# A change to a kernel

A Trainium2 kernel in raw Bass. Each change is traced through the code before it is run; then its result is given, and at the end why.

## The inputs

From the reference program:

~~~python
D_MODEL = 1024
BATCH = 1
SEQ = 512
DEPTH = 2
N_MIXERS = 2
RMS_EPS = 1e-6
L2_EPS = 1e-6
GDN_HEADS = 8
GDN_DK = 128
GDN_DV = 128
GDN_CONV = 4
GDN_CHUNK = 64
GDN_QK_WIDTH = GDN_HEADS * GDN_DK
GDN_V_WIDTH = GDN_HEADS * GDN_DV
GDN_IN_WIDTH = 2 * GDN_QK_WIDTH + 2 * GDN_V_WIDTH + 2 * GDN_HEADS
DIL_GROUPS = ((128, 1), (512, 4), (2048, 16))
N_DIL_GROUPS = 3
DIL_HEADS_PER_GROUP = 8
DIL_HEAD_DIM = 64
DIL_TOTAL_HEADS = N_DIL_GROUPS * DIL_HEADS_PER_GROUP
DIL_IN_WIDTH = 3 * DIL_TOTAL_HEADS * DIL_HEAD_DIM
DIL_OUT_WIDTH = DIL_HEADS_PER_GROUP * DIL_HEAD_DIM
ALIBI_MAX_BIAS = 8.0
FFN_HIDDEN = -(-8 * D_MODEL // (3 * 256)) * 256
GRID_W = 64
CTX_LEN = 256
HEAD_DIM = 64
NA_HEADS = 6
NA_WIN_R = 8
NA_WIN_C = 16
SG_GROUPS = 4
SG_CHUNK = 128
GQA_Q_HEADS = 6
GQA_KV_HEADS = 2
Q_BLOCK = 128
ROPE_THETA = 10000.0
D_A = NA_HEADS * HEAD_DIM
D_B = SG_GROUPS * HEAD_DIM
D_C = GQA_Q_HEADS * HEAD_DIM
D_MIX = D_A + D_B + D_C
D_KV_C = GQA_KV_HEADS * HEAD_DIM
N_MOD = 6
def setup_inputs(seed=0):
    out = dict(first_inputs(seed))
    for name, value in second_inputs(seed + 1).items():
        if name != "x":
            out[name + "_2"] = value
    return out
def setup_inputs(seed=0):
    import zlib
    import numpy as np
    out = dict(_drawn_inputs(seed))
    spreads = {}
    factors = {'norm_mix': 4.924,
     'norm_ffn': 4.906,
     'gdn_norm_w': 8.0,
     'dil_q_norm': 8.0,
     'dil_k_norm': 8.0,
     'b_mod_2': 3.411,
     'rpb_2': 40.598,
     'b_s_2': 31.312,
     'g_sgu_2': 31.084,
     'g_q_2': 8.0,
     'g_k_2': 8.0,
     'g_out_2': 8.0}
    for name, (base, spread) in spreads.items():
        noise = np.random.default_rng([zlib.crc32(name.encode()), seed]).standard_normal(out[name].shape)
        drawn = base * np.exp(spread * noise) if base else spread * noise
        out[name] = jnp.asarray(drawn.astype(out[name].dtype))
    for name, factor in factors.items():
        out[name] = (out[name] * factor).astype(out[name].dtype)
    return out
~~~

## The kernel

This version passes the check below. Parts that the changes do not touch are left out, as marked.

~~~python
from contextlib import ExitStack
from functools import partial
import itertools
import numpy as np
import concourse.bass as bass
from concourse import mybir
F32 = mybir.dt.float32
F32R = mybir.dt.float32r
ALU = mybir.AluOpType
ACT = mybir.ActivationFunctionType
AX = mybir.AxisListType.X
M, A_, SUB = ALU.mult, ALU.add, ALU.subtract
S, LC, D = 512, 256, 1024
# ... lines 14 to 18 left out
UN = 37392
# ... lines 20 to 23 left out
K_ID, K_ONE, K_BONE, K_EPS, K_SEL, K_SUM, K_RES = 0, 128, 256, 384, 389, 391, 398
# ... lines 25 to 93 left out
    def at(self, *name):
        if self.counting and name not in self.stands:
            return None, 0
        return self.stands[name]
# ... lines 98 to 100 left out
    def done(self, *name):
        self.n += 16
        self.book.stands[name] = (self.sem, self.n)
        return self.sem, 16
# ... lines 105 to 111 left out
    def done(self, *name):
        self.n += 1
        self.book.note(name, self.sem, self.n)
        return self.sem, 1
    def mark(self, *name):
        self.book.note(name, self.sem, self.n)
    def wait_ge(self, sem, n):
        if n and self.seen.get(id(sem), 0) < n:
            self.seen[id(sem)] = n
            self.e.wait_ge(sem, n)
class Ring:
# ... lines 123 to 127 left out
        self.i, self.held, self.kept, self.only = 0, [None] * len(self.tiles), set(), None
    def limit(self, *slots):
        self.only = slots or None
# ... lines 131 to 134 left out
    def take(self, *name):
        while self.i % len(self.tiles) in self.kept or self.only and self.i % len(self.tiles) not in self.only:
            self.i += 1
        s = self.i % len(self.tiles)
        self.i += 1
        before, self.held[s] = self.held[s], name
        self.slot[name] = s
        return self.tiles[s], before
    def take_at(self, slots, *name):
        before = [self.held[s] for s in slots]
# ... lines 145 to 221 left out
    def __init__(self, parts, w, values, bias=None, bias_ready=None):
        self.parts, self.w, self.values, self.bias, self.bias_ready = parts, w, values, bias, bias_ready
# ... lines 224 to 234 left out
def build(nc, a, out):
    ctx = ExitStack()
    with ctx:
# ... lines 238 to 248 left out
        KC = sb("KC", [128, K_RES])
# ... lines 250 to 259 left out
        U = nc.alloc_sbuf_tensor_at("U", [128, UN], F32, offset=base)
        H = U[:, 0:4096].rearrange("p (a b) -> p a b", a=8)
        psum = ctx.enter_context(nc.psum_tensor("ps", [128, 4096], F32))[:, :]
        banks = [psum[:, 512 * i:512 * i + 512] for i in range(8)]
        ident = KC[:, K_ID:K_ID + 128]
# ... lines 265 to 280 left out
        at = book.at
# ... lines 282 to 325 left out
        def tp(outs):
            for o, i in outs:
                k = i.shape[0]
                x = pe.e.transpose(o, i, ident[0:k, 0:k])
            return x
        def activate(o, i, fn, **kw):
            if fn in (ACT.Exp, ACT.Ln) and act.table != "log":
                act.e.preload_act_table_set("natural_log_exp_and_others")
                act.table = "log"
            elif fn in (ACT.Silu, ACT.Gelu_apprx_tanh, ACT.Sigmoid):
                act.table = "other"
            return act.e.activation(o, i, fn, **kw)
        def act_square(src, n, *name):
# ... lines 339 to 341 left out
            activate(q[:, 0:n], src, ACT.Square).then_inc(*act.done("square", *name))
# ... lines 343 to 352 left out
        def act_rstd(n, scale, eps, *name):
            rr, before = RR.take(*name)
            act.wait_ge(*at("sum", *name))
# ... lines 356 to 417 left out
        def pe_products(pieces, wh, lead=1, between={}, idle={}):
# ... lines 419 to 422 left out
            for what, p, n, s in steps(pieces, lead):
# ... lines 424 to 439 left out
                group = [p] if not early else head if p is head[-1] else []
# ... lines 441 to 542 left out
            dve.e.tensor_tensor(X[:, n, :], X[:, n, :], ps, A_).then_inc(*dve.done("ps", *name))
# ... lines 544 to 550 left out
        def act_border(tag, total, raw, n):
# ... lines 552 to 555 left out
            else:
                activate(total, X[:, 0, :], ACT.Square).then_inc(*act.done("square", tag, 0))
# ... lines 558 to 630 left out
        def act_ffn_w_in(tag, c, ps=(0, 1)):
# ... lines 632 to 636 left out
        def dve_ffn_w_in(tag, c, ps=(0, 1), final=True):
# ... lines 638 to 959 left out
        def act_unit(tag, c, j, mid, early):
# ... lines 961 to 992 left out
            activate(q[:, HALF[1]], ps, ACT.Silu).then_inc(*act.done("ps", "sum", tag, c, j, "a"))
            hi("t3", "t4", "b22")
        def dve_unit(tag, c, j, take_out, mid, early):
# ... lines 996 to 1015 left out
            dve.e.tensor_tensor(q[:, HALF[0]], q[:, HALF[0]], b, A_).then_inc(*dve.done("ps", "sum", tag, c, j, "b"))
# ... lines 1017 to 1033 left out
            dve.e.tensor_tensor(g[:, HALF[0]], g[:, HALF[0]], c_, A_).then_inc(*dve.done("ps", "sum", tag, c, j, "c"))
# ... lines 1035 to 1222 left out
        def pe_joint_unit(c, j, outs):
            banks = {}
            def product(i, x, first, last):
                w, h = PRODUCTS[i]
                if x not in banks:
                    banks[x] = bank("sum", J, c, j, x)
                    PS.keep("sum", J, c, j, x)
# ... lines 1230 to 1241 left out
                if last:
                    PS.release("sum", J, c, j, x)
# ... lines 1244 to 1447 left out
        def act_joint_unit(c, j, mid):
            n = next_unit(c, j)
            ps = PS.of("sum", J, c, j, "a")[:, 0:384]
# ... lines 1451 to 1476 left out
            activate(Q_J[:, JH[1]], ps, ACT.Silu).then_inc(*act.done("ps", "sum", J, c, j, "a"))
            hi("b22", "t4")
        def dve_joint_outs(c, i0, i1, take_out, after=lambda i, st, m: None):
# ... lines 1480 to 1483 left out
        def dve_joint_unit(c, j, take_out, mid):
            n = next_unit(c, j)
            b, c_, d = (PS.of("sum", J, c, j, x)[:, 0:384] for x in "bcd")
# ... lines 1487 to 1496 left out
            dve.e.tensor_tensor(Q_J[:, JH[0]], Q_J[:, JH[0]], b, A_).then_inc(*dve.done("ps", "sum", J, c, j, "b"))
# ... lines 1498 to 1504 left out
            dve.e.tensor_tensor(U_J[:, JH[1]], U_J[:, JH[1]], c_, A_).then_inc(*dve.done("ps", "sum", J, c, j, "c"))
# ... lines 1506 to 1514 left out
            dve.e.tensor_tensor(U_J[:, JH[0]], U_J[:, JH[0]], d, A_).then_inc(*dve.done("ps", "sum", J, c, j, "d"))
            for x in (("ps", "sum", J, c, j, "d"), ("ps", "sum", J, c, j, "a"), ("silu 1", J, c, j)):
# ... lines 1517 to 1626 left out
        def act_ffn_gate(tag, ns, c, j, s):
            n = ns[s]
            q, before = SQ.take("gate", tag, c, j, s)
# ... lines 1630 to 1637 left out
        def dve_ffn_gate(tag, ns, c, j, s, between=None):
# ... lines 1639 to 1641 left out
            else:
                g, before = TG.take(*name)
# ... lines 1644 to 1737 left out
        def act_ffn1(tag, before, then=None, early=(), mid={}):
# ... lines 1739 to 1743 left out
        def pool_ffn1(tag, before, mid={}, then=None):
# ... lines 1745 to 1753 left out
        def dve_ffn1(tag, before, l, then=None, early=(), mid={}, last=None):
# ... lines 1755 to 1759 left out
        ROW = [view(U[:, NB:NB + 104], (26, 4)), view(U[:, NB + 104:NB + 156], (26, 2))]
        RWF = [view(U[:, NB + 160:NB + 208], (4, 12)), view(U[:, NB + 208:NB + 232], (2, 12))]
        RWR = [view(ru(NB + 160, 48), (4, 12)), view(ru(NB + 208, 24), (2, 12))]
        AK = [U[:, NB + 232 + 8 * s:NB + 240 + 8 * s] for s in range(2)]
        AGB = U[:, NB + 248:NB + 264]
        CS = U[:, NB + 264:NB + 274]
# ... lines 1766 to 1768 left out
        def place(wz, ct, rt, sums=None):
            cbr = [wz + 368, wz + 464]
            z = sums or wz
            return Place(view(U[:, z:z + 256], (8, 32)), view(U[:, wz + 256:wz + 296], (5, 8)),
                         U[:, wz + 296:wz + 301], [view(U[:, wz + 304 + 32 * s:wz + 336 + 32 * s], (8, 4)) for s in range(2)],
                         [view(ru(o, 96), (8, 12)) for o in cbr], [view(U[:, o:o + 96], (8, 12)) for o in cbr],
# ... lines 1775 to 1820 left out
        def dve_norm_weights(N, P):
            J = N.J
            if N.gain is not None:
                dve.wait_ge(*at("norm sums", N.tag))
                dve.e.reduce_sum(P.g5s, P.g5, AX).then_inc(*dve.done("norm sum", N.tag))
# ... lines 1826 to 1829 left out
        def pe_norm_columns(N, P):
            for s in N.streams:
                for i in range(2):
                    ps = bank("columns", N.tag, s, i)
                    pe.wait_ge(*at("norm column", N.tag, s))
                    tp([(ps[0:3 * N.J, k * 128:(k + 1) * 128], P.cbf[s][:, 4 * i + k, 0:3 * N.J]) for k in range(4)]
                       ).then_inc(*pe.done("columns", N.tag, s, i))
            if N.gain is not None:
                ps = bank("consts", N.tag)
                pe.wait_ge(*at("norm sum", N.tag))
# ... lines 1840 to 1857 left out
        def pe_stat(N, P, s, p, square=None):
# ... lines 1859 to 1876 left out
        def act_sums(N, s):
            n = NS2[s]
            rr, before = RR.take("sums", N.tag, s)
# ... lines 1880 to 1894 left out
        def norm_rows(eng, N, s, part):
# ... lines 1896 to 1916 left out
            elif part == 3:
                eng.wait_ge(*at("ps", "sums", N.tag, s))
                eng.wait_ge(*at("consts there", N.tag))
                then(eng.e.tensor_tensor(r[:, R_A:R_A + 3, :], row(R_M).unsqueeze(1).broadcast_to([128, 3, n]),
                                          CS[:, 0:3].unsqueeze(2).broadcast_to([128, 3, n]), M))
# ... lines 1922 to 1924 left out
                then(eng.e.tensor_tensor(row(R_T2), row(R_A), CS[:, 5:6].broadcast_to([128, n]), M))
# ... lines 1926 to 1928 left out
            elif part == 1:
# ... lines 1930 to 1938 left out
                then(eng.e.tensor_tensor(row(R_W), row(R_W), CS[:, 7:8].broadcast_to([128, n]), A_))
                eng.e.tensor_scalar(row(R_V2), row(R_W), 0.0, 1.0, ALU.max, M).then_inc(*eng.done("var", N.tag, s, 1))
                then(eng.e.tensor_tensor(r[:, R_MR:R_U + 1:R_U - R_MR, :], r[:, R_M:R_A + 1:R_A - R_M, :],
                                          row(R_R).unsqueeze(1).broadcast_to([128, 2, n]), M), "row mr", N.tag, s)
                then(eng.e.tensor_scalar(row(R_U), row(R_U), 0.0 - ALPHA, 1.0, M, M))
                eng.e.tensor_tensor(row(R_M2), row(R_U), CS[:, 8:9].broadcast_to([128, n]), A_).then_inc(
                    *eng.done("row m2", N.tag, s))
            else:
                eng.wait_ge(*at("rstd rows", N.tag, s, 1))
                eng.wait_ge(*at("row m2", N.tag, s))
                then(eng.e.tensor_tensor(r[:, R_RR:R_RR + 4, :], r[:, R_R:R_R + 4, :],
                                          row(R_R2).unsqueeze(1).broadcast_to([128, 4, n]), M), "rows", N.tag, s)
# ... lines 1951 to 1968 left out
        def spread(o, s, row, name):
            for b in range(NS2[s] // 128):
                t = pe.e.matmul(o[:, b * 128:(b + 1) * 128], ROW[s][:, row, b:b + 1].broadcast_to([128, 128]), ident,
                                start=True, stop=True)
            t.then_inc(*pe.done(*name))
        def pe_spread(N, s):
# ... lines 1975 to 1979 left out
            tp([(ps[0:3 * J, b * 128:(b + 1) * 128], RWF[s][:, b, 0:3 * J]) for b in range(n // 128)]).then_inc(
                *pe.done("rows turned", N.tag, s))
# ... lines 1982 to 1985 left out
        def act_spread(N, P, s):
            n, J = NS2[s], N.J
            act.wait_ge(*at("rows turned", N.tag, s))
            activate(P.rt[s][0:3 * J, 0:n], PS.of("rows", N.tag, s)[0:3 * J, 0:n], ACT.Copy).then_inc(
                *act.done("ps", "rows", N.tag, s))
        def pe_rank(N, P, s, k, add=False):
# ... lines 1992 to 2001 left out
        def pe_add(N, s, k):
            pe.wait_ge(*at("scaled", N.tag, s, k))
            pe.e.matmul(PS.of("rank", N.tag, s, k)[:, 0:NS2[s]], ident, norm_to(N, s)[:, k, :], start=False, stop=True
# ... lines 2005 to 2047 left out
        def act_residual(N, s):
            for i in range(1 if s else 2):
                rr, before = RR.take("residual", N.tag, s, i)
# ... lines 2051 to 2084 left out
        MIX, MOD_ROW = {}, {}
        def mod_row(l):
            return MOD_ROW[l]
        def wide(job):
            return job.w > 512
        def attn_l(tag, n, e):
            w = step_jobs(tag, n)[0].w
            return (MIX["L"][n % 3] if w <= 512 else MIX["wide L"][n % 2])[:, w * e:w * e + w]
        def attn_p(tag, n):
            return MIX["P"][n % 2] if not step_wide(tag, n) else MIX["wide P"][n % 2]
        def attn_l_chunk(tag, n, c):
            return (MIX["L"][n % 3] if not step_wide(tag, n) else MIX["wide L"][n % 2])[:, 512 * c:512 * c + 512]
        def step_jobs(tag, n):
            return MIX[tag][n].jobs
        def step_wide(tag, n):
            return step_jobs(tag, n)[0].w > 512
        def step_chunks(tag, n):
            return range(2 * step_jobs(tag, n)[0].w // 512)
        def stats(n, e):
            return MIX["stats"][:, 16 * (n % 4) + 8 * e:16 * (n % 4) + 8 * e + 8]
        def both_stats(n, i):
            return MIX["stats"][:, 16 * (n % 4):16 * (n % 4) + 16].rearrange("p (e x) -> p e x", e=2)[:, :, i]
# ... lines 2107 to 2119 left out
        def pe_scores(tag, n):
# ... lines 2121 to 2123 left out
            for i in range(parts):
                for e, job in enumerate(jobs):
                    q, k, off = job.parts[i]
                    t = pe.e.matmul(pss[e][:, off:off + int(np.prod(k.shape[1:]))], q, k, start=True, stop=True)
            t.then_inc(*pe.done("score", tag, n))
        def pe_turned(tag, m, c):
            jobs = step_jobs(tag, m)
            ps = bank(tag, m, "turn", c)
            if m == 0 and c == 0:
                pe_keep_busy((tag, m, "turn", c), 8)
            for e in range(512 * c // jobs[0].w, (512 * c + 511) // jobs[0].w + 1):
                pe.wait_ge(*at("exp", tag, m, e))
            L = attn_l_chunk(tag, m, c)
            tp([(hs4(ps, i), hs4(L, i)) for i in range(4)]).then_inc(*pe.done("turned", tag, m, c))
# ... lines 2138 to 2155 stand in the diff
            for nm in ready:
                pe.wait_ge(*at(*nm))
            for n in range(n_steps + 3):
                chunks = list(step_chunks(tag, n - 2)) if 0 <= n - 2 < n_steps else []
                if n < first_wide(tag):
                    side(n)
                    pe_scores(tag, n)
                    for c in chunks:
                        pe_turned(tag, n - 2, c)
                    if n >= 3:
                        pe_values(tag, n - 3)
                else:
                    if n == first_wide(tag):
# ... lines 2169 to 2184 left out
        def first_wide(tag):
            return min(n for n in range(len(MIX[tag])) if step_wide(tag, n))
        def dve_tops(tag, n):
            jobs = step_jobs(tag, n)
            dve.wait_ge(*at("score", tag, n))
            if jobs[0].bias is None:
                for e, job in enumerate(jobs):
                    ps = (three_banks(tag, n, "score")[:, job.w * e:job.w * e + job.w] if wide(job)
                          else PS.of(tag, n, e, "score")[:, 0:job.w])
                    dve.e.tensor_reduce(stats(n, e)[:, 3:4], ps, AX, ALU.max, negate=True).then_inc(
# ... lines 2195 to 2199 left out
            for e, job in enumerate(jobs):
                halves = lambda z: z.rearrange("p (a b) -> p a b", a=2)
                dve.wait_ge(*at(*job.bias_ready))
                dve.e.tensor_tensor_reduce(halves(attn_l(tag, n, e)), halves(PS.of(tag, n, e, "score")), job.bias, 1.0,
                                           0.0 - 3e38, A_, ALU.max, stats(n, e)[:, 0:1]).then_inc(
                    *dve.done("ps", tag, n, e, "score"))
            dve.wait_ge(*at("ps", tag, n, 1, "score"))
            dve.e.tensor_scalar(both_stats(n, 3), both_stats(n, 0), -1.0, None, M).then_inc(*dve.done("top", tag, n))
        def copied(eng, copy, tag, m, c):
            eng.wait_ge(*at("turned", tag, m, c))
# ... lines 2210 to 2214 left out
        def dve_copies(tag, m, c):
            return c == 1 and (step_wide(tag, m) or m % 2 == 1)
# ... lines 2217 to 2225 left out
        def dve_attention(tag, side):
            n_steps = len(MIX[tag])
            for n in range(n_steps + 3):
                m = n - 2
                if 0 <= m < n_steps and n >= first_wide(tag):
                    dve_copied(tag, m)
                if n >= first_wide(tag):
                    dve_out(tag, n - 3)
                side(n)
                if n < n_steps:
                    dve_tops(tag, n)
                if 0 <= m < n_steps and n < first_wide(tag):
                    dve_copied(tag, m)
# ... lines 2239 to 2245 stand in the diff
        def dve_out(tag, j):
            o, ps, row = MIX[tag][j].out, PS.of(tag, j, "value"), MIX["row"][j % 2]
            dve.wait_ge(*at("value", tag, j))
            if MIX[tag][j].behind:
                dve.wait_ge(*at(*MIX[tag][j].behind))
            if j > 1:
                dve.wait_ge(*at("out", tag, j - 2))
            dve.e.tensor_copy(row, ps[:, 128:256]).then_inc(*dve.done("rden row", tag, j))
            dve.wait_ge(*at("rden row", tag, j))
            x, r = (z if len(o.shape) == 2 else z.rearrange("p (r c) -> p r c", r=8) for z in (ps[:, 0:128], row))
            dve.e.tensor_tensor(o, x, r, M).then_inc(*dve.done("ps", tag, j, "value"))
            dve.mark("out", tag, j)
        def act_exp(tag, n):
            if step_wide(tag, n):
# ... lines 2260 to 2263 left out
            for e, job in enumerate(step_jobs(tag, n)):
                L = attn_l(tag, n, e)
                if wide(job):
                    x = three_banks(tag, n, "score")[:, job.w * e:job.w * e + job.w]
                else:
                    x = PS.of(tag, n, e, "score")[:, 0:job.w] if job.bias is None else L
                activate(L, x, ACT.Exp, bias=stats(n, e)[:, 3:4], accum_out=stats(n, e)[:, 4:5]).then_inc(
                    *act.done("exp", tag, n, e))
                if job.bias is None and not wide(job):
                    act.mark("ps", tag, n, e, "score")
            if wide(job):
                act.mark("ps", tag, n, "score")
        def act_attention(tag, side, behind_exp):
            n_steps = len(MIX[tag])
            for n in range(n_steps + 3):
                side(n)
                chunks = list(step_chunks(tag, n - 2)) if 0 <= n - 2 < n_steps else []
                late = n >= first_wide(tag)
# ... lines 2282 to 2294 left out
        def pe_mod(l, c, half):
# ... lines 2296 to 2309 left out
            tp([(ps[:, j * 128:(j + 1) * 128], mod_row(l)[:, j * 128:(j + 1) * 128]) for j in range(4)]).then_inc(
                *pe.done("mod turned", l, c))
        def dve_mod(l, c, half):
            if half == 0:
                dve.wait_ge(*at("mod", l, c))
                if c:
                    dve.wait_ge(*at("mod turned", l, c - 1))
# ... lines 2317 to 2319 left out
            dve.wait_ge(*at("mod turned", l, c))
# ... lines 2321 to 2323 left out
            dve.e.tensor_reduce(z, groups, AX, A_).then_inc(*dve.done("ps", "mod", l, c, "turn"))
            dve.wait_ge(*at("ps", "mod", l, c, "turn"))
            dve.e.scalar_tensor_tensor(z, z, 1.0 if c in (2, 3, 8, 9) else 0.0,
                                       COL[:, o:o + 4].unsqueeze(2).broadcast_to([128, 4, 2]), A_, A_).then_inc(
# ... lines 2328 to 2343 left out
        CV = new_ring([arena(bufs[4] + 1024, 516), U[:, UX + 3072:UX + 3588]])
# ... lines 2345 to 2428 left out
        def gates():
# ... lines 2430 to 2438 left out
            def on_dve(n, s, ps, name):
# ... lines 2440 to 2451 left out
                dve.e.tensor_copy(rg, rs).then_inc(*dve.done("g sum"))
# ... lines 2453 to 2455 left out
        def pe_gates_turned():
            ps, pb = bank("gates turned"), bank("beta turned")
            pe.wait_ge(*at("g sum"))
            pe.wait_ge(*at("beta"))
            tp([(ps[:, c * 8:c * 8 + 8], rg[:, c * 128:(c + 1) * 128]) for c in range(4)]).then_inc(
                *pe.done("g turned"))
            for c in range(4):
                t = pe.e.transpose(pb[:, c * 8:8 + c * 8], rb[:, c * 128:(c + 1) * 128], ident[32:40, 32:40])
            t.then_inc(*pe.done("gates turned"))
        def dve_gates_turned():
            ps, pb = PS.of("gates turned"), PS.of("beta turned")
            dve.wait_ge(*at("gates turned"))
            dve.e.tensor_copy(GC.rearrange("p a b -> p (a b)"), ps[:, 0:32]).then_inc(*dve.done("gc"))
            dve.mark("ps", "gates turned")
            dve.e.tensor_copy(BT.rearrange("p a b -> p (a b)"), pb[:, 0:32]).then_inc(*dve.done("bt"))
            dve.mark("ps", "beta turned")
# ... lines 2472 to 2511 left out
        def conv_evac(tag, hg, w, dst):
            def raw(n):
                return hg == 0 and w == 0 and n < 2
            def on_act(n, s, ps, name):
                c, before = CV.take(*name)
# ... lines 2517 to 2584 left out
        def act_keys_decayed(hg, c):
            h0 = hg * 4
            act.wait_ge(*at("kb"))
            act.wait_ge(*at("k turned", hg, c))
            for h in range(4):
                activate(hs4(kbe[:, c, :], h), hs4(PS.of("k turned", hg, c), h), ACT.Copy,
                         scale=KB[:, c, h0 + h:h0 + h + 1]).then_inc(*act.done("k beta decayed", hg, c, h))
            act.mark("k beta decayed", hg, c)
        def act_values_weighed(hg, c):
            act.wait_ge(*at("bt"))
            act.wait_ge(*at("v turned", hg, c))
            for h in range(4):
                activate(hs4(vb[:, c, :], h), hs4(PS.of("v turned", hg, c), h), ACT.Copy,
                         scale=BT[:, c, hg * 4 + h:hg * 4 + h + 1]).then_inc(*act.done("v weighed", hg, c, h))
            act.mark("ps", "v turned", hg, c)
        def pe_heads(hg, i):
# ... lines 2601 to 2604 left out
            if 5 <= i <= 8:
                h = i - 5
                hh = hg * 4 + h
                pe.wait_ge(*at("g sum"))
                pe.wait_ge(*at("beta"))
                pg, pb = bank("g row", hg, h), bank("beta row", hg, h)
                pe.e.matmul(pg, ident[0:8, hh:hh + 1].broadcast_to([8, 128]), rg, start=True, stop=True).then_inc(
                    *pe.done("g row", hg, h))
                pe.e.matmul(pb, ident[32:40, 32 + hh:33 + hh].broadcast_to([8, 128]), rb, start=True, stop=True,
# ... lines 2614 to 2663 left out
        def pool_heads(hg, i):
# ... lines 2665 to 2670 left out
            if 7 <= i <= 10:
# ... lines 2672 to 2674 left out
                pool.e.tensor_tensor(c4(DT, h), c4(DT, h), TRI.unsqueeze(1).broadcast_to([128, 4, 128]), M).then_inc(
# ... lines 2676 to 2731 left out
        def pe_gdn(hg):
# ... lines 2733 to 2766 left out
            for c in range(4):
# ... lines 2768 to 2782 left out
                if c < 3:
# ... lines 2784 to 2786 left out
                    t.then_inc(*pe.done("state sum", hg, c + 1))
# ... lines 2788 to 2820 left out
        def pe_keys_turned(hg, c):
            ps = bank("k turned", hg, c)
            pe.wait_ge(*at("k beta", hg, 3))
            tp([(hs4(ps, h), sl4(k_, h, c)) for h in range(4)]).then_inc(*pe.done("k turned", hg, c))
        def pe_values_turned(hg, c):
            ps = bank("v turned", hg, c)
            pe.wait_ge(*at("silu", hg, 11))
            tp([(hs4(ps, h), sl4(v, h, c)) for h in range(4)]).then_inc(*pe.done("v turned", hg, c))
        def pe_small(hg, g):
# ... lines 2830 to 2832 left out
            for b in range(8):
                for r in QU:
                    t = pe.e.matmul(ps[r, 32 * b:32 * b + 32], ident[r, r], AB[r, g, b, r], start=True, stop=True)
# ... lines 2836 to 2949 left out
        def dve_gdn(hg):
# ... lines 2951 to 2973 left out
            dve.e.tensor_copy(T64[o, :, :, 0:32], by_block(PS.of("pair t", hg))[o]).then_inc(*dve.done("ps", "pair t", hg))
# ... lines 2975 to 2990 left out
            for c in range(3):
                ps = PS.of("state", hg, c + 1)
                dve.wait_ge(*at("state sum", hg, c + 1))
# ... lines 2994 to 3008 left out
        def dve_keys_tailed(hg, c):
            tail = TL[:, c, hg * 4:hg * 4 + 4].unsqueeze(2).broadcast_to([128, 4, 128])
# ... lines 3011 to 3013 left out
            dve.e.tensor_tensor(c4(ktl, c), p4(PS.of("k turned", hg, c)), tail, M).then_inc(
                *dve.done("ps", "k turned", hg, c))
            dve.mark("k tailed", hg, c)
        def dve_small(hg, g):
# ... lines 3018 to 3020 left out
            dve.e.tensor_tensor(TP[:, g, 1], by_block(PS.of("small", hg, g))[:, 0],
                                GM[:, 1:2, :].broadcast_to([128, 8, 32]), M).then_inc(*dve.done("ps", "small", hg, g))
            dve.wait_ge(*at("ps", "small", hg, g))
            dve.e.tensor_tensor(TP[:, g, 1], GM[:, 6:7, :].broadcast_to([128, 8, 32]), TP[:, g, 1], SUB).then_inc(
# ... lines 3025 to 3030 left out
        def dve_masked(hg, n, g):
            dve.wait_ge(*at("mask", hg, n, g))
            dve.e.tensor_tensor(XP[:, g], by_block(PS.of("mask", hg, n, g))[:, 0],
                                GM[:, n + 1:n + 2, :].broadcast_to([128, 8, 32]), M).then_inc(
# ... lines 3035 to 3043 left out
        def pool_gdn(hg):
# ... lines 3045 to 3059 left out
            pool.wait_ge(*at("k turned", hg, 3))
# ... lines 3061 to 3070 left out
        o_gdn = Stream("o gdn", sum((rows_of(o[0], 4) for o in OH), []), sum((rows_of(o[1], 4) for o in OH), []), S)
# ... lines 3072 to 3095 left out
        LD = [[U[:, o + 512 * e:o + 512 * e + 512] for e in range(2)] for o in (0, 1024, 2048)]
# ... lines 3097 to 3119 left out
        def pe_head_sum(name):
# ... lines 3121 to 3125 left out
            pe.e.matmul(ps, BONES, lo, start=False, stop=True).then_inc(*pe.done("sum", "head", name))
# ... lines 3127 to 3129 left out
        def head_norm(dst, g, scale, eps):
# ... lines 3131 to 3145 left out
            def on_pool(n, s, ps, name):
                (hi, lo), before = SPLIT.take("head", name)
                pool.wait_ge(*at("square", "head", name, 0))
                if before:
                    pool.wait_ge(*at("sum", *before))
# ... lines 3151 to 3207 left out
        def pe_dil_turn(p):
            b0 = dil_from(p) // 128
            for e in range(2):
                ps = bank("dil", p, e, "turn")
                pe.wait_ge(*at("dil exp", p, e))
                tp([(hs4(ps, b), hs4(LD[p % 3][e], b)) for b in range(b0, 4)]).then_inc(*pe.done("dil turned", p, e))
# ... lines 3214 to 3226 left out
        def dve_dil_top(p):
            (i, hs), c0 = dil_step(p), dil_from(p)
            for e, h in enumerate(hs):
# ... lines 3230 to 3232 left out
                if p > 2:
                    dve.wait_ge(*at("dil turned", p - 3, e))
# ... lines 3235 to 3241 left out
        def act_dil_exp(p):
            i, hs = dil_step(p)
            for e, h in enumerate(hs):
                act.wait_ge(*at("dil top", p, e))
                for g, (a0, a1) in enumerate(((dil_from(p), 256), (256, 512))):
                    L, st = LD[p % 3][e][:, a0:a1], SD[h // 4][:, i, g, :, h % 4]
                    activate(L, L, ACT.Exp, bias=st[:, 0:1], accum_out=st[:, 1:2]).then_inc(
                        *act.done("dil exp", p, e, g))
                act.mark("dil exp", p, e)
        def act_dil_p(p):
            a0 = dil_from(p)
            for e in range(2):
                act.wait_ge(*at("dil turned", p, e))
# ... lines 3255 to 3267 left out
        def pe_dil_meet(z, step):
            if step == 0:
                ps = bank("dil meet", z, 0)
                pe.wait_ge(*at("dil exp", 8 * z + 7, 1))
                tp([(fourth(ps[0:8, :], i), SD[z][:, i, 1, :, :].rearrange("p b c -> p (b c)")) for i in range(4)]
                   ).then_inc(*pe.done("dil meet", z, 0))
            elif step == 1:
                ps = bank("dil meet", z, 1)
                pe.wait_ge(*at("dil row", z, 0))
                tp([(ps[:, 8 * j:8 * j + 8], ROWS_[0:8, 128 * j:128 * j + 128]) for j in range(4)]).then_inc(
                    *pe.done("dil meet", z, 1))
            elif step == 2:
                ps = bank("dil meet", z, 2)
                pe.wait_ge(*at("dil weights", z))
                tp([(ps[0:4, 128 * j:128 * j + 128], SC_[z][:, j, 1, :]) for j in range(4)]).then_inc(
                    *pe.done("dil meet", z, 2))
            else:
                ps = bank("dil meet", z, 3)
                pe.wait_ge(*at("dil row", z, 1))
                tp([(ps[:, 4 * i:4 * i + 4], fourth(ROWS_[0:4, :], i)) for i in range(4)]).then_inc(
                    *pe.done("dil meet", z, 3))
        def dve_dil_meet(z, step):
# ... lines 3290 to 3292 left out
                dve.e.tensor_copy(ROWS_[0:8, :], ps[0:8, :]).then_inc(*dve.done("ps", "dil meet", z, 0))
                dve.mark("dil row", z, 0)
            elif step == 1:
                p2 = ps[:, 0:32].rearrange("p (j b c) -> p j b c", j=4, b=2)
                own = SD[z][:, :, 0, :, :]
                dve.e.tensor_copy(SB_[z], p2).then_inc(*dve.done("ps", "dil meet", z, 1))
# ... lines 3299 to 3310 left out
                dve.e.reciprocal(SI_[z], SN_[z]).then_inc(*dve.done("dil rden", z))
                dve.wait_ge(*at("dil rden", z))
                dve.e.tensor_tensor(SC_[z], SC_[z], SI_[z].unsqueeze(2).broadcast_to([128, 4, 2, 4]), M).then_inc(
                    *dve.done("dil weights", z))
            elif step == 2:
                dve.e.tensor_copy(ROWS_[0:4, :], ps[0:4, :]).then_inc(*dve.done("ps", "dil meet", z, 2))
# ... lines 3317 to 3324 left out
        def dil_weigh(eng, z, i, part):
            o = OD[:, i, part, 256 * z:256 * z + 256].rearrange("p (a b) -> p a b", a=4)
            eng.e.tensor_tensor(o, o, SC_[z][:, i, part, :].unsqueeze(2).broadcast_to([128, 4, 64]), M).then_inc(
                *eng.done("dil weighed", z, i, part))
        def pe_dil_join(f):
            z = f // 2
            ps = bank("dil o", f)
            for i in range(4):
                pe.wait_ge(*at("dil weighed", z, i, 0))
                pe.e.matmul(hs4(ps, i), OD[:, i, 0, f * 128:(f + 1) * 128], ident, start=(i == 0), stop=False)
            for i in range(4):
                pe.wait_ge(*at("dil weighed", z, i, 1))
                t = pe.e.matmul(fourth(ps, i), OD[:, i, 1, f * 128:(f + 1) * 128], ident, start=False, stop=(i == 3))
# ... lines 3338 to 3472 left out
        XC = view(U[:, UN - 2048:UN], (8, LC))
        HC = view(U[:, UN - 4096:UN - 2048], (8, LC))
        AMAX = UN - 4096 - 4096
        o2 = [0]
        def take(*shape):
            v_ = arena(o2[0], *shape)
            o2[0] += int(np.prod(shape))
            assert o2[0] <= AMAX, o2
            return v_
        QA, QAX, KA, KAX = take(3, S), take(3, LC), take(3, S), take(3, LC)
        VA, VAX = take(4, 384), take(2, 384)
        ZB, ZBX = take(4, 512), take(2, 512)
        QC, QCX, KCx, KCX = take(3, S), take(3, LC), take(1, S), take(1, LC)
        VC, VCX = take(4, 128), take(2, 128)
        nm = 4096 + o2[0]
        NM = take(N_NA)
        WS = take(4, 128)
        GS = take(256)
        VW = take(8, 384)
        spare = 4096 + o2[0]
        eb = 4096 + o2[0]
        EB = [take(768) for _ in range(4)]
        ez = 4096 + o2[0]
        EZ = take(256)
# ... lines 3497 to 3503 stand in the diff
        MIX["wide P"] = [NM[:, 0:1536], U[:, wide_at + 3072:wide_at + 4608]]
        assert spare + 4096 + 2048 + 3072 <= 4096 + AMAX
        MASK, CO, SI, RM = NM[:, 0:768], NM[:, 768:1280], NM[:, 1280:1792], NM[:, 1792:1920]
        HP = [[view(ru(o, 8 * n), (8, n)) for o in (hi, lo)]
              for hi, lo, n in ((spare, 0, S), (spare + 4096, UN - 4096, LC))]
        XS, HS, NS2 = [X, XC], [H, HC], [S, LC]
        RAW = [H, HC]
        OTS = [view(U[:, 3 * S:5 * S], (4, 256)), view(U[:, UN - 4096 + 3 * LC:UN - 4096 + 5 * LC], (2, 256))]
        MGv = [part_views(4096, 20480, 8, S), part_views(8192, 10240, 8, LC)]
        WHM, WHO = [wh_ring(spare + 6144, i) for i in ((0, 1, 2), (2, 1, 0))], [wh_ring(24576) for _ in range(2)]
        H2 = [view(U[:, 4096:8192], (8, S)), view(U[:, 10240:12288], (8, LC))]
# ... lines 3515 to 3520 left out
        N_IN = [Norm(("ln mix", 0), [1, 0], lambda s, k: ("xc in",) if s else ("z", ("ln mix", 0), 0, k),
                     mods(0, 1), mods(0, 0), None, ("ln mix", 0), HS, HPS[0], HPS[1]),
                Norm(("ln mix", 1), [1, 0], lambda s, k: ("z", ("ln mix", 1), s, k),
                     mods(1, 1), mods(1, 0), C_LN + 16, ("ln mix", 1), HS, HPS[0], HPS[1])]
# ... lines 3525 to 3542 left out
        def streams(l):
            out_ = [Stream((("ln mix", l), s), rows_of(HP[s][0], 8), rows_of(HP[s][1], 8), NS2[s]) for s in range(2)]
# ... lines 3545 to 3551 left out
        def store_both(one, two):
            def on_act(n, s, ps, name):
                act.wait_ge(*at(*name))
                activate(one[s][:, n, :], ps[:, 0:384], ACT.Copy).then_inc(*act.done("first values", *name))
# ... lines 3556 to 3570 left out
        def turned(l):
# ... lines 3572 to 3609 left out
        def in_pieces(l):
# ... lines 3611 to 3614 left out
            ev = turned(l)
# ... lines 3616 to 3649 left out
        def act_ctx_mid():
# ... lines 3651 to 3654 left out
            def squares():
                act.wait_ge(*at("xc in"))
                for k in range(8):
                    activate(HC[:, k, :], XC[:, k, :], ACT.Square).then_inc(*act.done("square", N.tag, 1, k))
# ... lines 3659 to 3769 left out
        def act_in(l):
            N, P, head = N_IN[l], P_FFN, in_pieces(l)[0:3]
            taken = [(p.tag, p.n, 1) for p in head]
            def take(j):
                p = head[j]
                p.evac.act(p.n, 1, PS.of(*product_name(p, p.n, 1)), product_name(p, p.n, 1))
# ... lines 3776 to 3791 left out
            for j in range(3):
                take(j)
# ... lines 3794 to 3798 left out
            act.e.dma_start(GS, a["g_sgu"][l:l + 1, :].broadcast_to([128, 256])).then_inc(*lane("gs").done("gs", l))
# ... lines 3800 to 3840 left out
        def sp_values(l):
            for t in range(4):
                sp.wait_ge(*at("ps", "product", ("va", l), t, 0))
            if l:
                sp.wait_ge(*at("end", ("mix", 0), "pe"))
# ... lines 3846 to 3854 left out
        def bias_tile(l, h):
            return U[:, bias_at(l, h):bias_at(l, h) + 768]
        def local_bias(l, h, j):
            x, z = bias_at(l, h) + 256 * (0, 1, 1, 2)[j], nm + 768 if l and h < 2 else ez
            return U[:, x:x + 2 * (z - x)].rearrange("p (a b) -> p a b", a=2)[:, :, 0:256]
        def third_groups(l):
            return ([(1, 0), (1, 1)] if l == 0 else []) + [(0, t) for t in range(4)]
        def mix_steps(l):
            out_ = []
            for a in range(3):
                for j in range(4):
                    jobs = []
                    for e, h in enumerate((2 * a, 2 * a + 1)):
# ... lines 3868 to 3870 left out
                        jobs.append(Job([(qv, kv, 0), (qv, KAX[pb, a, :], 256)], 512,
                                        [VW[:, 2 * j + i, hv] for i in range(2)] + [VAX[:, i, hv] for i in range(2)],
                                        local_bias(l, h, j), ("bias", "mix", l, h)))
# ... lines 3874 to 3883 left out
            for s, t in third_groups(l):
                for tile in range(3):
# ... lines 3886 to 3896 left out
                    out_.append(Step(jobs, RAW[s][:, 5 + tile, t * 128:(t + 1) * 128],
                                     ("sum", "local", l, s) if tile else None))
# ... lines 3899 to 3901 left out
        def pool_bias(l, h):
            pool.wait_ge(*at("rpb", l, h))
            pool.wait_ge(*at("nm", l))
            pool.e.tensor_tensor(bias_tile(l, h), bias_tile(l, h), MASK, A_).then_inc(*pool.done("bias", "mix", l, h))
        def gate_tiles(l, i):
            s, t = mix_outs(l)[i]
            zb = (ZB, ZBX)[s]
            return STS[:, i, :], zb[:, t, 0:256], zb[:, t, 256:512], OTS[s][:, t, :]
        def dve_gating(l, i, part):
            st, u, vv, o = gate_tiles(l, i)
# ... lines 3912 to 3921 left out
            else:
                dve.wait_ge(*at("gate mix", l, i))
                for g in range(4):
                    dve.e.scalar_tensor_tensor(o[:, g * 64:(g + 1) * 64],
                                               PS.of("gate mix", l, i)[:, g * 64:(g + 1) * 64],
                                               col(C_BS + 4 * l + g), u[:, g * 64:(g + 1) * 64], A_, M).then_inc(
                        *dve.done("gate out", l, i, g))
                dve.mark("ps", "gate mix", l, i)
        def act_gating(l, i, part):
            st, u, vv, o = gate_tiles(l, i)
# ... lines 3932 to 3936 left out
        def pe_gating(l, i, part):
            st, u, vv, o = gate_tiles(l, i)
            if part == 2:
                ps = bank("gate mix", l, i)
                pe.wait_ge(*at("gate v", l, i))
                pe.wait_ge(*at("ws", l))
                for g in range(4):
                    t = pe.e.matmul(ps[:, g * 64:(g + 1) * 64], WS[:, g, :], vv[:, g * 64:(g + 1) * 64],
                                    start=True, stop=True)
                t.then_inc(*pe.done("gate mix", l, i))
        def act_gated_square(l, i):
            s, t = mix_outs(l)[i]
# ... lines 3949 to 3955 stand in the diff
            act.wait_ge(*at("group sum", l, len(outs) - 1))
            activate(cc, cc, ACT.Ln, scale=1.0 / 256, bias=e1).then_inc(*act.done("group ln", l))
            act.wait_ge(*at("group ln", l))
            activate(cc, cc, ACT.Exp, scale=-0.5).then_inc(*act.done("group rstd", l))
        def dve_gated_norm(l):
            dve.wait_ge(*at("group rstd", l))
            for n, (s, t) in enumerate(mix_outs(l)):
                dve.e.tensor_scalar(OTS[s][:, t, :], OTS[s][:, t, :], SG[:, n:n + 1], None, M).then_inc(
                    *dve.done("group out", l, n))
            dve.mark("group out", l)
        def pe_back(l, k):
            for s in range(2 - l):
                ps = bank("back", l, k, s)
                pe.wait_ge(*at("group out", l))
                tp([(ps[:, t * 128:(t + 1) * 128], OTS[s][:, t, (k - 3) * 128:(k - 2) * 128])
# ... lines 3971 to 3981 left out
        def act_local_square(l, s, a):
            act.wait_ge(*at("out", ("mix", l), local_last(l, a)))
            if a == 2:
                before = SQ.take("local", l, s)[1]
                if before:
                    act.wait_ge(*at("sq read", *before))
            activate(local_square(l, s, a), RAW[s][:, a, :], ACT.Square).then_inc(*act.done("local square", l, s, a))
        def pe_local_sum(l, s):
# ... lines 3990 to 3994 left out
            pe.mark("sum", "local", l, s)
# ... lines 3996 to 4008 left out
        def act_third_square(l, i):
            s, c = third_place(l, i)
            q, before = SQ.take("third", l, i)
            act.wait_ge(*at("out", ("mix", l), third_end(l, i)))
            if before:
                act.wait_ge(*at("sq read", *before))
            activate(view(q[:, 0:384], (3, 128)), RAW[s][:, 5:8, c], ACT.Square).then_inc(
                *act.done("square", "third", l, i))
        def pe_third_sum(l, i):
# ... lines 4018 to 4022 left out
            pe.mark("sum", "third", l, i)
# ... lines 4024 to 4051 left out
        def side_steps(l):
            steps_, local = MIX["mix", l], mix_steps(l)[1]
# ... lines 4054 to 4062 left out
        for l_ in range(2):
            MIX["mix", l_] = mix_steps(l_)[0]
        def sp_mix(l):
# ... lines 4066 to 4072 left out
            for n in range(len(MIX["mix", l])):
                if n == local_last(0, 0) + 1 and l == 0:
                    sp.wait_ge(*at("step", ("mix", l), n - 1))
# ... lines 4076 to 4081 left out
        def pool_mix(l):
# ... lines 4083 to 4089 left out
            def hi(k):
                for s in range(2 - l):
                    pool.wait_ge(*at("merged", l, s, k))
                    pool.e.tensor_copy(MGv[s][0][:, k, :], MGv[s][2][:, k, :]).then_inc(
                        *pool.done("x hi", ("merge", l, s), k))
            for n in range(len(steps_) + 3):
                if n in third_:
                    pool_third(l, third_[n])
                for k in local_.get(n, ()):
                    hi(k)
                if n in back:
# ... lines 4101 to 4106 stand in the diff
            steps_, third, n1, gate, back, local_ = side_steps(l)
            def side(n):
                if n in gate:
                    pe_gating(l, *gate[n])
                if n == local_sum_at(l):
                    for s in range(2 - l):
                        pe_local_sum(l, s)
                if n in back:
                    pe_back(l, back[n])
                if n in third_:
                    pe_third_sum(l, third_[n])
# ... lines 4118 to 4123 left out
            pe_attention(("mix", l), side, (("end", ("in", l), "act"), ("end", ("in", l), "dve")))
            pe.mark("end", ("mix", l), "pe")
        def act_mix(l):
            steps_, third, n1, gate, back, local_ = side_steps(l)
            tag = ("mix", l)
# ... lines 4129 to 4157 left out
        def dve_mix(l):
            steps_, third, n1, gate, back, local_ = side_steps(l)
            tag = ("mix", l)
# ... lines 4161 to 4190 left out
        def o_pieces(l, pe_then={}, act_then={}, dve_then={}):
            N, P, ready = N_POST[l], P_O, ("y", ("ln mix", 1)) if l else ("alpha x",)
# ... lines 4193 to 4208 left out
        def o_splits(l):
            n = len(MIX["mix", l])
# ... lines 4211 to 4362 left out
                dve.e.scalar_tensor_tensor(x, ps, MODS[l][:, 40 + m, s:s + 1], x, M, A_).then_inc(*dve.done("ps", *name))
# ... lines 4364 to 4514 left out
        def restart(counting):
# ... lines 4516 to 4518 left out
            for l_ in ring_filled + list(lanes.values()):
# ... lines 4520 to 4603 left out
~~~

## The check

Each version is built for the chip and then run in the instruction-level simulator with its race detector on. The run must end, and the outputs must be finite and agree with the reference within bounds. A version can fail by a data race, a semaphore race, a deadlock, NaN or inf, wrong values, a read of memory that it has not written, or a refusal by the build. The simulator fills memory that was never written with NaN and refuses most reads of bytes that still belong to an earlier tile.

## Change 1, to the kernel above

~~~diff
--- before.py
+++ after.py
@@ -2138,18 +2138,17 @@
         def pe_values(tag, m):
             jobs, P = step_jobs(tag, m), attn_p(tag, m)
             ps = bank(tag, m, "value")
+            pe.wait_ge(*at("rden", tag, m))
+            tp([(ps[:, 128:256], MIX["rden"][step_wide(tag, m)])]).then_inc(
+                *pe.done("rden turned", tag, m))
             for c in step_chunks(tag, m):
                 pe.wait_ge(*at("p", tag, m, c))
             n = len(jobs[0].values)
             for i in range(n):
                 for e, job in enumerate(jobs):
                     o = job.w * e + 128 * i
-                    pe.e.matmul(ps[64 * e:64 * e + 64, 0:128], job.values[i], P[:, o:o + 128], start=(i == 0),
-                                stop=(i == n - 1))
-            pe.wait_ge(*at("rden", tag, m))
-            for e in range(2):
-                t = pe.e.matmul(ps[64 * e:64 * e + 64, 128:256], stats(m, e)[:, 3:4].broadcast_to([128, 64]), ident,
-                                start=True, stop=True)
+                    t = pe.e.matmul(ps[64 * e:64 * e + 64, 0:128], job.values[i], P[:, o:o + 128], start=(i == 0),
+                                    stop=(i == n - 1))
             t.then_inc(*pe.done("value", tag, m))
         def pe_attention(tag, side, ready):
             n_steps = len(MIX[tag])
@@ -2239,7 +2238,11 @@
                 if 0 <= m < n_steps:
                     for e in range(2):
                         dve.wait_ge(*at("exp", tag, m, e))
-                    dve.e.reciprocal(both_stats(m, 3), both_stats(m, 4)).then_inc(*dve.done("rden", tag, m))
+                    if m:
+                        dve.wait_ge(*at("rden turned", tag, m - 1))
+                    dve.e.reciprocal(MIX["rden"][step_wide(tag, m)].rearrange("p (e x) -> p e x", e=2),
+                                     both_stats(m, 4).unsqueeze(2).broadcast_to([128, 2, 64])).then_inc(
+                        *dve.done("rden", tag, m))
                 if 3 <= n < first_wide(tag):
                     dve_out(tag, n - 3)
                 dve.mark("step", tag, n)
@@ -3497,7 +3500,8 @@
         MIX["L"], MIX["P"] = [take(1024) for _ in range(3)], [take(1024) for _ in range(2)]
         MIX["stats"] = take(64)
         MOD_ROW[1] = take(512)
-        STS, SG, SCR = take(6, 24), take(24), take(256)
+        STS, SG = take(6, 24), take(24)
+        MIX["rden"] = [U[:, o:o + 128] for o in (4096 + o2[0], 31552)]
         MIX["row"] = [NM[:, 1536 + 128 * i:1664 + 128 * i] for i in range(2)]
         wide_at = 24576 + 2048
         MIX["wide L"] = [U[:, wide_at + 1536 * i:wide_at + 1536 * i + 1536] for i in range(2)]
@@ -3949,7 +3953,7 @@
             act.wait_ge(*at("gate out", l, i, 3))
             if i:
                 act.wait_ge(*at("group sum", l, i - 1))
-            activate(SCR, OTS[s][:, t, :], ACT.Square, accum_out=SG[:, i:i + 1]).then_inc(*act.done("group sum", l, i))
+            activate(gate_tiles(l, i)[2], OTS[s][:, t, :], ACT.Square, accum_out=SG[:, i:i + 1]).then_inc(*act.done("group sum", l, i))
         def act_gated_norm(l):
             outs = mix_outs(l)
             cc = SG[:, 0:len(outs)]
@@ -4101,6 +4105,7 @@
                     hi(back[n])
                 if n == first_wide(("mix", l)) + 4:
                     pool.wait_ge(*at("group rstd", l))
+                    pool.wait_ge(*at("rden turned", ("mix", l), first_wide(("mix", l)) - 1))
                     pool_norm_weights(N_POST[l], P_O)
             pool_third(l, last_third(l))
         def pe_mix(l):
~~~

### Trace

1. The hunks, in order.
   - `pe_values`: the "rden" wait moves ahead of the "p" waits. Two broadcast matmuls from `stats(m, e)[:, 3:4]` become one transpose of `MIX["rden"][step_wide]` into `ps[:, 128:256]`, with a new name "rden turned". "value" now sits on the last value matmul.
   - `dve_attention`: the reciprocal reads `both_stats(m, 4)` broadcast to [128, 2, 64] and writes `MIX["rden"]`, behind a wait on "rden turned" of m-1.
   - Layout: `SCR` goes. `MIX["rden"]` is two 128-column ranges of `U`, at 4096+o2[0] and at 31552.
   - `act_gated_square`: the scratch output becomes `gate_tiles(l, i)[2]`.
   - `pool_mix`: one added wait on "rden turned" of the last narrow step.

2. Same numbers? `rearrange("p (e x) -> p e x", e=2)` makes column 64e+x hold 1/sum of job e for row p. The transpose gives ps[64e+x, 128+p] = that value. The old matmul of a [128, 64] broadcast against `ident` gave the same on partitions 64e..64e+63. Shapes: source [128, 2], unsqueezed and broadcast to [128, 2, 64]; output [128, 2, 64]; `tp` takes k=128 and all of `ident`. A stride-0 input is a plain read for VectorE and the output is in SBUF. The values agree.

3. Does transposing first harm the bank's accumulation? The transpose fills columns 128:256. Then value matmuls with `start=(i == 0)` clear bits over partitions 0-63 (e=0) and 64-127 (e=1). The Trainium skill's PSUM page states that such a clear touches the bits of the bank and quadrants, not the data. Nothing accumulates into 128:256, and the value groups start after the transpose, in disjoint quadrants. So the transposed columns survive and no partial sum is disturbed. The old order instead cleared bits after the values, and they were read the same way.

4. Does "value" still cover the transpose? `dve_out` waits on "value" and copies `ps[:, 128:256]`. Variable `t` is bound on the final (i, e), whose increment follows the transpose on PE. The TensorE page states that matmuls complete in program order, and a transpose is a matmul in that mode. Covered.

5. Is rden written before PE reads it, and held until then? `pe.wait_ge(*at("rden", tag, m))` precedes `tp`. For m=0 there is no reuse within the layer. For m=1, DVE at n=3 waits on ("rden turned", tag, 0). For a middle step m=6, it waits on m=5. At m=first_wide the buffer changes, and the same wait applies. For layer 1's m=0 the write follows "exp", which follows scores issued on PE after layer 0's transposes. The reciprocal's own input waits on both "exp" increments.

6. Can the new DVE wait make a cycle? In the narrow part, DVE iteration n=m+2 does tops(m+2), copies of m, reciprocal(m), then `dve_out(tag, n - 3)`, which is dve_out(m-1). That next call waits on "value" of m-1, later on PE than "rden turned" of m-1. At n=3: wait for turned 0, then value 0. In the wide part `dve_out(tag, n - 3)` already stands before the reciprocal. So DVE was already held at least as far within the same iteration, and value(m-1) does not need rden(m).
   On PE, the moved wait swaps places with the "p" waits, and the old matmuls between them carried no increment, so only the early "rden turned" is newly published. No cycle appears.

7. Addresses. Takes: Q/K 4608, VA/VAX 2304, ZB/ZBX 3072, QC..KCX 3072, VC/VCX 768, so nm=17920. With N_NA=1920 (the last slice of NM), WS 512, GS 256, VW 3072, `spare`=23680; EB 3072, EZ 256 bring o2 to 22912. Then L 3072, P 2048, stats 64, MOD_ROW 512, STS 144, SG 24: o2=28776. rden 0 spans 32872 to 33000, immediately after SG and inside the old SCR; the arena ends at 33296. N_NA's definition is left out, but any value keeps rden 0 in SCR's old range.

8. rden 1 spans 31552 to 31680. Narrow P[1] spans 31104 to 32128, so the two overlap. Wide P[1] ends at 26624+4608=31232, clear. Could DVE overwrite a narrow P still being read? The first write is at n=first_wide+2, m=first_wide. In that iteration `dve_out(tag, n - 3)` has waited on "value" of first_wide-1, the last narrow value product. All narrow P reads are complete. Writers of P ran before those products. This overlap closes.

9. Other tenants. `WHM` begins at 29824 and by the assert spans 3072 columns, to 32896; it crosses both ranges. Its reads belong to the input products, ahead of the mix on PE, and DVE writes rden only after mix scores and exps. The places of P_O and NB are in left-out lines, so their distance from 31552 cannot be formed here.

10. The pool wait. `pool_norm_weights(N_POST[l], P_O)` was guarded by "group rstd", which ends SCR use. rden 0 in that range is last read by the transpose of step first_wide-1, exactly the name added: `("rden turned", ("mix", l), first_wide - 1)`. It matches `pe.done("rden turned", tag, m)`. PE reaches it at iteration first_wide+2 at latest by the printed order, while Pool is at first_wide+4, so Pool waits on earlier work.

11. The gating scratch. `[2]` is `vv`, [128, 256], the same shape as the OTS input. Its last readers are PE's gate matmuls. ACT waits "gate out" 3, and DVE's gate out waited on "gate mix", so those reads are complete. ZB spans 11008 to 13056. The context merge at 10240 reaches 11008 only from k=3, which follows "group out", hence all group sums. A later reader of vv is not printed; each tile i has its own vv, so the write leaves other tiles alone.

12. Stats: column 3 now keeps the negated maximum. ACT uses it as the Exp bias before the reciprocal; slot n%4 is rewritten by tops of n+4 after DVE waited for exp of n. No remaining PE reader.

13. Weighing: the riskiest access is the wide reciprocal buffer at 31552 inside narrow P[1], closed by `dve.wait_ge(*at("value", tag, j))` in `dve_out` for j=first_wide-1. The residue is unseen tenants of that range. The forecast is a pass.

Verdict before the run: it passes the check (chance of passing: 80 in 100).

### Result

The version passed the check. It also gave the right result on a Trainium2 chip.

## Why change 1 passed

A near version failed with a data race:

~~~text
RaceCondition: Single-core race (core 0)
WRITE(U_55) without proper synchronization with prior op WRITE(U_55) which is DVE instruction #1801, but this WRITE is only synchronized with DVE instructions through #1796.
Prior Instruction I-23556 : DVE Reciprocal out=[dt.float32@U_55_set+32872:[[37392, 128], [1, 128]]] in=[dt.float32@U_55_set+32164:[[37392, 128], [8, 2], [0, 64]]]  update:S[dve_result]++1
Current Instruction I-31100 :  PL Memset out=[dt.float32@U_55_set+32972:[[37392, 128], [1, 4]]] mode=Const constant=1065353216  update:S[pool_result]++1
~~~

From that version to this one:

~~~diff
--- before.py
+++ after.py
@@ -2140,5 +2140,5 @@
             ps = bank(tag, m, "value")
             pe.wait_ge(*at("rden", tag, m))
-            tp([(ps[:, 128:256], MIX["rden"])]).then_inc(
+            tp([(ps[:, 128:256], MIX["rden"][step_wide(tag, m)])]).then_inc(
                 *pe.done("rden turned", tag, m))
             for c in step_chunks(tag, m):
@@ -2241,5 +2241,5 @@
                     if m:
                         dve.wait_ge(*at("rden turned", tag, m - 1))
-                    dve.e.reciprocal(MIX["rden"].rearrange("p (e x) -> p e x", e=2),
+                    dve.e.reciprocal(MIX["rden"][step_wide(tag, m)].rearrange("p (e x) -> p e x", e=2),
                                      both_stats(m, 4).unsqueeze(2).broadcast_to([128, 2, 64])).then_inc(
                         *dve.done("rden", tag, m))
@@ -3502,5 +3502,5 @@
         MOD_ROW[1] = take(512)
         STS, SG = take(6, 24), take(24)
-        MIX["rden"] = take(128)
+        MIX["rden"] = [U[:, o:o + 128] for o in (4096 + o2[0], 31552)]
         MIX["row"] = [NM[:, 1536 + 128 * i:1664 + 128 * i] for i in range(2)]
         wide_at = 24576 + 2048
@@ -4106,4 +4106,5 @@
                 if n == first_wide(("mix", l)) + 4:
                     pool.wait_ge(*at("group rstd", l))
+                    pool.wait_ge(*at("rden turned", ("mix", l), first_wide(("mix", l)) - 1))
                     pool_norm_weights(N_POST[l], P_O)
             pool_third(l, last_third(l))
~~~

The easiest place to break is the reciprocal buffer next to Pool's norm weights. `pool_norm_weights(N_POST[l], P_O)` runs at `first_wide(("mix", l)) + 4`, while wide steps still take reciprocals.

The near version kept one buffer, `MIX["rden"] = take(128)`, at columns 32872 to 33000 of `U`. Its message pairs the DVE Reciprocal I-23556 with the Pool Memset I-31100 of four columns at 32972. Those four columns lie inside the buffer. Pool was synchronised with DVE only through #1796, and the reciprocal is #1801. Its "group rstd" wait orders the gating sums and names no reciprocal. In the kernel before the change the range held `SCR`, whose last write, the "group sum" activation, precedes "group rstd", so that wait sufficed.

The passing version sends wide reciprocals to 31552 through `MIX["rden"][step_wide(tag, m)]`. The range at 32872 is then last used by step `first_wide - 1`. Pool's wait on "rden turned" of that step comes after its transpose, which itself waited for the reciprocal.

The message does not say whether #1801 is a narrow or a wide step. The body of `pool_norm_weights` is not printed, so that the memset belongs to it is inferred from the place of the added wait. Either change alone was not run. The deciding rule, that overlapping writes on two engines need an ordering chain, comes from the message.

The trace in hindsight. The forecast was right. Step 10 decided it: the added Pool wait names the last user of the range at 32872. Step 7's 32872 agrees with the message. 

Step 13 ranked the overlap with narrow P[1] first, though the near run broke at a Pool write in the range at 32872. Step 9 left the places of `P_O` and `NB` open; the message puts a Pool write at 32972, and the printed lines do not show which of them holds it. Step 10's claim about where PE reaches the transpose rests on left-out wide-branch lines, and step 9's account of `WHM` readers on a guess. The pass shows that the simulator found no conflict at 31552; the chip result was also right.

To carry over. When a scratch range is given to a value that later loop steps keep rewriting, check whether the wait guarding the range's next tenant covers the new value's last write and read, not only the old scratch's last write.
